# A change to a kernel

A Trainium2 kernel in Tile. Each change is traced through the code before it is run; then its result is given, and at the end why.

## The reference

~~~python
import jax, jax.numpy as jnp
from jax import lax
import numpy as np
D_MODEL = 2048
BATCH = 1
SEQ = 256
DEPTH = 2
CONV_CH = 512
CONV_K = 31
SC_CH = 512
SC_K = 3
N_HEADS = 12
HEAD_DIM = 64
ATT_W = N_HEADS * HEAD_DIM
DIL_GROUPS = ((128, 1), (512, 4), (2048, 16))
HEADS_PER_GROUP = N_HEADS // len(DIL_GROUPS)
ATT_OUT = HEADS_PER_GROUP * HEAD_DIM
Q_BLOCK = 64
N_BRANCH = 3
D_FF = -(-8 * D_MODEL // (3 * 256)) * 256
N_IN = 2 * CONV_CH + 3 * SC_CH + 3 * ATT_W + N_BRANCH * D_MODEL
NORM_EPS = 1e-6
LN_EPS = 1e-5
NEG = -1e30
kernel_name = "hybrid_gated_conformer_shortconv_dilated_alibi_encoder"
def rmsnorm(x, g):
    xf = x.astype(jnp.float32)
    y = xf * lax.rsqrt(jnp.mean(xf * xf, axis=-1, keepdims=True) + NORM_EPS)
    return (y * g.astype(jnp.float32)).astype(x.dtype)
def layernorm(x, g, b):
    xf = x.astype(jnp.float32)
    mu = jnp.mean(xf, axis=-1, keepdims=True)
    var = jnp.mean(jnp.square(xf - mu), axis=-1, keepdims=True)
    y = (xf - mu) * lax.rsqrt(var + LN_EPS)
    return (y * g.astype(jnp.float32) + b.astype(jnp.float32)).astype(x.dtype)
def depthwise_conv(x, w, pad):
    c = x.shape[-1]
    return lax.conv_general_dilated(
        x, w[:, None, :].astype(x.dtype), window_strides=(1,), padding=[(pad, pad)],
        dimension_numbers=("NWC", "WIO", "NWC"), feature_group_count=c)
def alibi_slopes(n):
    return (2.0 ** (-8.0 * np.arange(1, n + 1) / n)).astype(np.float32)
def dilated_window_attention(q, k, v, slopes, dilation, half):
    bt, s, h, dh = q.shape
    L = s // dilation
    nb = -(-L // Q_BLOCK)
    lp = nb * Q_BLOCK
    kb_len = Q_BLOCK + 2 * half
    def split(t):
        return t.reshape(bt, L, dilation, h, dh).transpose(0, 3, 2, 1, 4)
    qs, ks, vs = split(q), split(k), split(v)
    qs = jnp.pad(qs, ((0, 0), (0, 0), (0, 0), (0, lp - L), (0, 0)))
    pad_k = ((0, 0), (0, 0), (0, 0), (half, lp - L + half), (0, 0))
    ks = jnp.pad(ks, pad_k)
    vs = jnp.pad(vs, pad_k)
    idx = np.arange(nb)[:, None] * Q_BLOCK + np.arange(kb_len)[None, :]
    kb = jnp.take(ks, idx, axis=3)
    vb = jnp.take(vs, idx, axis=3)
    qb = qs.reshape(bt, h, dilation, nb, Q_BLOCK, dh)
    scores = jnp.einsum("bhrnqd,bhrnkd->bhrnqk", qb.astype(jnp.float32),
                        kb.astype(jnp.float32)) * (HEAD_DIM ** -0.5)
    rel = np.arange(kb_len)[None, :] - half - np.arange(Q_BLOCK)[:, None]
    kpos = idx - half
    valid = (np.abs(rel) <= half)[None] & ((kpos >= 0) & (kpos < L))[:, None, :]
    dist = (dilation * np.abs(rel)).astype(np.float32)
    bias = -slopes[:, None, None] * dist[None]
    scores = jnp.where(valid, scores + bias[:, None, None], NEG)
    lse = jax.nn.logsumexp(scores, axis=-1)
    p = jnp.exp(scores - lse[..., None])
    out = jnp.einsum("bhrnqk,bhrnkd->bhrnqd", p.astype(v.dtype), vb)
    out = out.reshape(bt, h, dilation, lp, dh)[:, :, :, :L]
    out = out.transpose(0, 3, 2, 1, 4).reshape(bt, s, h, dh)
    lse = lse.reshape(bt, h, dilation, lp)[..., :L].transpose(0, 3, 2, 1).reshape(bt, s, h)
    return out, lse
def mixture_dilated_attention(q, k, v):
    slopes_all = alibi_slopes(N_HEADS)
    outs, lses = [], []
    for g, (window, dilation) in enumerate(DIL_GROUPS):
        sl = slice(g * HEADS_PER_GROUP, (g + 1) * HEADS_PER_GROUP)
        half = window // (2 * dilation)
        o, l = dilated_window_attention(q[:, :, sl], k[:, :, sl], v[:, :, sl],
                                        slopes_all[sl], dilation, half)
        outs.append(o)
        lses.append(l)
    w = jax.nn.softmax(jnp.stack(lses, axis=0), axis=0)
    o = jnp.sum(w[..., None] * jnp.stack(outs, axis=0).astype(jnp.float32), axis=0)
    bt, s = q.shape[0], q.shape[1]
    return o.reshape(bt, s, ATT_OUT).astype(q.dtype)
def setup_inputs(seed: int = 0) -> dict:
    key = jax.random.key(seed)
    ks = jax.random.split(key, 20)
    def nrm(k, shape, fan_in):
        return jax.random.normal(k, shape, jnp.float32) * (fan_in ** -0.5)
    def gain(k, shape):
        return 1.0 + 0.02 * jax.random.normal(k, shape, jnp.float32)
    def small(k, shape):
        return 0.02 * jax.random.normal(k, shape, jnp.float32)
    return {
        "x": jax.random.normal(ks[0], (BATCH, SEQ, D_MODEL), jnp.float32),
        "norm1_g": gain(ks[1], (DEPTH, D_MODEL)),
        "w_in": nrm(ks[2], (DEPTH, D_MODEL, N_IN), D_MODEL),
        "b_gate": small(ks[3], (DEPTH, N_BRANCH * D_MODEL)),
        "conv_a_w": nrm(ks[4], (DEPTH, CONV_K, CONV_CH), CONV_K),
        "conv_a_b": small(ks[5], (DEPTH, CONV_CH)),
        "ln_a_g": gain(ks[6], (DEPTH, CONV_CH)),
        "ln_a_b": small(ks[7], (DEPTH, CONV_CH)),
        "w_a_out": nrm(ks[8], (DEPTH, CONV_CH, D_MODEL), CONV_CH),
        "conv_b_w": nrm(ks[9], (DEPTH, SC_K, SC_CH), SC_K),
        "w_b_out": nrm(ks[10], (DEPTH, SC_CH, D_MODEL), SC_CH),
        "w_c_out": nrm(ks[11], (DEPTH, ATT_OUT, D_MODEL), ATT_OUT),
        "w_o": nrm(ks[12], (DEPTH, D_MODEL, D_MODEL), D_MODEL),
        "norm2_g": gain(ks[13], (DEPTH, D_MODEL)),
        "w_ffn_gate": nrm(ks[14], (DEPTH, D_MODEL, D_FF), D_MODEL),
        "w_ffn_up": nrm(ks[15], (DEPTH, D_MODEL, D_FF), D_MODEL),
        "w_ffn_down": nrm(ks[16], (DEPTH, D_FF, D_MODEL), D_FF),
        "final_g": gain(ks[17], (D_MODEL,)),
    }
def reference(x, norm1_g, w_in, b_gate, conv_a_w, conv_a_b, ln_a_g, ln_a_b, w_a_out,
              conv_b_w, w_b_out, w_c_out, w_o, norm2_g, w_ffn_gate, w_ffn_up, w_ffn_down,
              final_g):
    bt, s, _ = x.shape
    cuts = np.cumsum([2 * CONV_CH, 3 * SC_CH, ATT_W, ATT_W, ATT_W]).tolist()
    for l in range(DEPTH):
        h = rmsnorm(x, norm1_g[l])
        z = jnp.einsum("bsd,dn->bsn", h, w_in[l])
        za, zb, zq, zk, zv, zg = jnp.split(z, cuts, axis=-1)
        a = za[..., :CONV_CH] * jax.nn.sigmoid(za[..., CONV_CH:])
        a = depthwise_conv(a, conv_a_w[l], CONV_K // 2) + conv_a_b[l]
        a = jax.nn.silu(layernorm(a, ln_a_g[l], ln_a_b[l]))
        y_a = jnp.einsum("bsc,cd->bsd", a, w_a_out[l])
        gb, gc, u = jnp.split(zb, 3, axis=-1)
        y_b = jnp.einsum("bsc,cd->bsd", gb * depthwise_conv(gc * u, conv_b_w[l], SC_K // 2),
                         w_b_out[l])
        q = zq.reshape(bt, s, N_HEADS, HEAD_DIM)
        k = zk.reshape(bt, s, N_HEADS, HEAD_DIM)
        v = zv.reshape(bt, s, N_HEADS, HEAD_DIM)
        y_c = jnp.einsum("bsc,cd->bsd", mixture_dilated_attention(q, k, v), w_c_out[l])
        g_a, g_b, g_c = jnp.split(jax.nn.sigmoid(zg + b_gate[l]), N_BRANCH, axis=-1)
        m = g_a * y_a + g_b * y_b + g_c * y_c
        x = x + jnp.einsum("bsd,de->bse", m, w_o[l])
        h2 = rmsnorm(x, norm2_g[l])
        f = jax.nn.silu(jnp.einsum("bsd,df->bsf", h2, w_ffn_gate[l])) * \
            jnp.einsum("bsd,df->bsf", h2, w_ffn_up[l])
        x = x + jnp.einsum("bsf,fd->bsd", f, w_ffn_down[l])
    return rmsnorm(x, final_g)
_drawn_inputs = setup_inputs
def setup_inputs(seed=0):
    import zlib
    import numpy as np
    out = dict(_drawn_inputs(seed))
    spreads = {}
    factors = {'b_gate': 8.0,
     'conv_a_b': 3.246,
     'ln_a_g': 5.185,
     'ln_a_b': 6.511,
     'norm2_g': 3.019,
     'final_g': 2.826}
    for name, (base, spread) in spreads.items():
        noise = np.random.default_rng([zlib.crc32(name.encode()), seed]).standard_normal(out[name].shape)
        drawn = base * np.exp(spread * noise) if base else spread * noise
        out[name] = __import__('jax').numpy.asarray(drawn.astype(out[name].dtype))
    for name, factor in factors.items():
        out[name] = (out[name] * factor).astype(out[name].dtype)
    return out
~~~

## The kernel

This version passes the check below.

~~~python
from collections import deque
from contextlib import ExitStack
import concourse.bass as bass
import concourse.tile as tile
from concourse import mybir
from concourse.masks import make_identity
from concourse._compat import with_exitstack
F32 = mybir.dt.float32
F32R = mybir.dt.float32r
I32 = mybir.dt.int32
AF = mybir.ActivationFunctionType
OP = mybir.AluOpType
AX = mybir.AxisListType
P = 128
S = 256
D = 2048
KD = D // P
DEPTH = 2
CC = 512
NCT = CC // P
CK = 31
PADA = CK // 2
NH = 12
DH = 64
NG = 3
HPG = NH // NG
DFF = 5632
NSEG = 4
FPS = DFF // P // NSEG
NGATE = 3
DIL = 4
CL = S // DIL
NEG = -1e30
EPS_RMS = 1e-6
EPS_LN = 1e-5
SLOPES = [2.0 ** (-8.0 * i / NH) for i in range(1, NH + 1)]
N_ZA, N_QK, N_ZB, N_GT = 8, 12, 12, 48
NT_IN = N_ZA + N_QK + N_ZB + N_GT
C_N1, C_N2, C_BG, C_CB, C_LG, C_LB = 0, 16, 32, 80, 84, 88
C_CW = 92
C_SW = C_CW + NCT * CK
NCST = C_SW + NCT * 3
@with_exitstack
def trunk(ctx, tc, xt, win, wv, wy, wo, wgu, wd, cst, fin, dist, out):
    nc = tc.nc
    cp = ctx.enter_context(tc.tile_pool(name="cp", bufs=1))
    xp = ctx.enter_context(tc.tile_pool(name="xp", bufs=1))
    t1 = ctx.enter_context(tc.tile_pool(name="t1", bufs=28))
    t2 = ctx.enter_context(tc.tile_pool(name="t2", bufs=45))
    vp = ctx.enter_context(tc.tile_pool(name="vp", bufs=1))
    rp = ctx.enter_context(tc.tile_pool(name="rp", bufs=2))
    wp = ctx.enter_context(tc.tile_pool(name="wp", bufs=3))
    pa = ctx.enter_context(tc.tile_pool(name="pa", bufs=5, space=bass.MemoryType.PSUM))
    px = ctx.enter_context(tc.tile_pool(name="px", bufs=3, space=bass.MemoryType.PSUM))
    def tile1(name):
        return t1.tile([P, S], F32, tag="t1", name=name)
    def tile2(name):
        return t2.tile([P, 2 * S], F32, tag="t2", name=name)
    def tile2r(name):
        return t2.tile([P, 2 * S], F32R, tag="t2", name=name)
    def acc(name):
        return pa.tile([P, 2 * S], F32, tag="acc", name=name)
    def aux(name):
        return px.tile([P, 512], F32, tag="aux", name=name)
    chunks = []
    for l in range(DEPTH):
        if l == 0:
            chunks += [(win[l, n, h], 1024) for h in range(2) for n in range(2)]
        for n in range(0 if l else 2, N_ZA + N_QK):
            chunks += [(win[l, n, h], 1024) for h in range(2)]
        for g in range(NG):
            chunks += [(wv[l, g, h], 1024) for h in range(4)]
        for n in range(N_ZA + N_QK, N_ZA + N_QK + N_ZB):
            chunks += [(win[l, n, h], 1024) for h in range(2)]
        for j in range(KD):
            for i in range(NGATE):
                n = N_ZA + N_QK + N_ZB + j * NGATE + i
                chunks += [(win[l, n, h], 1024) for h in range(2)]
            chunks += [(wy[l, n], 1280) for n in BRANCHES[j]]
        for n in range(KD):
            chunks += [(wo[l, n, h], 1024) for h in range(2)]
        for s in range(NSEG):
            for n in range(2 * FPS):
                chunks += [(wgu[l, s * 2 * FPS + n, h], 1024) for h in range(2)]
            for n in range(KD):
                chunks += [(wd[l, s * KD + n], FPS * P)]
    pieces = []
    for ci, (src, n) in enumerate(chunks):
        cut = [(0, n)] if n <= 1024 else [(0, n // 256 * 128), (n // 256 * 128, n)]
        pieces += [(ci, a, b) for a, b in cut]
    raws, split = {}, {}
    state = {"load": 0, "split": 0, "use": 0}
    AHEAD_LOAD, AHEAD_SPLIT = 2, 2
    def load_to(ci):
        while state["load"] < min(ci, len(chunks)):
            i = state["load"]
            src, n = chunks[i]
            raw = wp.tile([P, FPS * P], F32, tag="raw", name="raw")
            nc.sync.dma_start(raw[:, :n], src)
            raws[i] = raw
            state["load"] += 1
    def split_to(pi):
        while state["split"] < min(pi, len(pieces)):
            i = state["split"]
            ci, a, b = pieces[i]
            load_to(ci + 1)
            wh = wp.tile([P, 1024], F32R, tag="wh", name="wh")
            wl = wp.tile([P, 1024], F32R, tag="wl", name="wl")
            with tc.high_priority(SOONER if state["use"] else 0):
                nc.scalar.copy(wh[:, :b - a], raws[ci][:, a:b])
                nc.vector.tensor_sub(wl[:, :b - a], raws[ci][:, a:b], wh[:, :b - a].bitcast(F32))
            split[i] = (wh, wl)
            if b == chunks[ci][1]:
                del raws[ci]
            state["split"] += 1
    beside = deque()
    def some(us):
        while beside and us > 0:
            f, cost = beside.popleft()
            f()
            us -= cost
    def drain():
        some(1e9)
    def piece():
        i = state["use"]
        load_to(min(len(chunks), pieces[min(i + 1, len(pieces) - 1)][0] + AHEAD_LOAD))
        split_to(i + AHEAD_SPLIT)
        state["use"] += 1
        _, a, b = pieces[i]
        wh, wl = split.pop(i)
        return wh, wl, (b - a) // P
    def product(dst, xs, budget=0.9):
        k = 0
        while k < len(xs):
            wh, wl, nk = piece()
            for i in range(nk):
                c = slice(i * P, (i + 1) * P)
                x = xs[k]
                last = k == len(xs) - 1
                nc.tensor.matmul(dst, wh[:, c], x, start=k == 0, stop=False)
                nc.tensor.matmul(dst[:, :S], wl[:, c], x[:, :S], start=False, stop=last)
                k += 1
            some(budget)
        return dst
    def products(dsts, xs):
        k = 0
        while k < len(xs):
            ws = [piece() for _ in dsts]
            nk = ws[0][2]
            for i in range(nk):
                c = slice(i * P, (i + 1) * P)
                last = k == len(xs) - 1
                for dst, (wh, wl, _) in zip(dsts, ws):
                    nc.tensor.matmul(dst, wh[:, c], xs[k], start=k == 0, stop=False)
                    nc.tensor.matmul(dst[:, :S], wl[:, c], xs[k][:, :S], start=False, stop=last)
                k += 1
    def joined(z, ps, r=None):
        t = tile1("half")
        nc.scalar.copy(t, ps[:, S:])
        nc.vector.tensor_add(z, ps[:, :S], t)
        if r is not None:
            nc.vector.tensor_mul(z, z, r)
        return z
    first = cp.tile([P, KD], F32, name="first")
    nc.scalar.dma_start(first, cst[:, 0, C_N1:C_N1 + KD])
    x4 = [xp.tile([P, 4, S], F32, name=f"x{k}") for k in range(KD // 4)]
    x = [x4[k // 4][:, k % 4] for k in range(KD)]
    for a, b, n in LOADS:
        nc.sync.dma_start(x4[a // 4][:, a % 4:a % 4 + b - a], xt[:, a:b])
        load_to(n)
    csb = cp.tile([P, DEPTH, NCST], F32, name="csb")
    nc.gpsimd.dma_start(csb, cst)
    fsb = cp.tile([P, KD], F32, name="fsb")
    nc.gpsimd.dma_start(fsb, fin)
    dsb = cp.tile([P, 3 * S], F32, name="dsb")
    nc.gpsimd.dma_start(dsb, dist)
    ident = cp.tile([P, P], F32, name="ident")
    make_identity(nc, ident)
    ones = cp.tile([P, 1], F32, name="ones")
    nc.gpsimd.memset(ones, 1.0)
    on_c = cp.tile([P, P], F32, name="on_c")
    nc.gpsimd.memset(on_c, 1.0 / CC)
    apad = cp.tile([P, NCT, S + 2 * PADA], F32, name="apad")
    nc.gpsimd.memset(apad, 0.0)
    bpad = cp.tile([P, NCT, S + 2], F32, name="bpad")
    nc.gpsimd.memset(bpad, 0.0)
    def by_time(a):
        return a.rearrange("p (i c) -> p c i", c=DIL)
    def by_class(a):
        return a.rearrange("p (c i) -> p c i", c=DIL)
    class Norm:
        def __init__(self, gs):
            self.gs = gs
            self.n = 0
            self.xs = [None] * KD
            self.later = []
        def take(self, k):
            xs = self.xs[k] = tile2r("xs")
            g = self.gs[k]
            nc.scalar.activation(xs[:, :S], x[k], AF.Copy, scale=g)
            nc.vector.scalar_tensor_tensor(xs[:, S:], x[k], g, xs[:, :S].bitcast(F32), op0=OP.mult, op1=OP.subtract)
        def square(self, k):
            sq = tile1("sq")
            nc.scalar.activation(sq, x[k], AF.Square)
            if self.n < KD - 1:
                if self.n == 0:
                    self.sums = [sq]
                else:
                    nc.gpsimd.tensor_add(self.sums[0], self.sums[0], sq)
            else:
                self.sums.append(sq)
            self.n += 1
        def finish(self):
            self.r = inv_root(self.sums, D, EPS_RMS, "r")
        def scaled(self, k):
            t = tile1("xr")
            nc.gpsimd.tensor_mul(t, x[k], self.r)
            xs = tile2r("xs")
            g = self.gs[k]
            nc.scalar.activation(xs[:, :S], t, AF.Copy, scale=g)
            nc.vector.scalar_tensor_tensor(xs[:, S:], t, g, xs[:, :S].bitcast(F32), op0=OP.mult, op1=OP.subtract)
            self.later.append(xs)
            if k == KD - 1:
                self.xs = self.later
    def inv_root(sums, n, eps, name):
        return by_column(token_root(sums, n, eps), name)
    def token_root(sums, n, eps):
        ps = aux("ms")
        for b in range(2):
            for i, t in enumerate(sums):
                nc.tensor.matmul(ps[:, b:b + 1], t[:, b * P:(b + 1) * P], ones, start=i == 0, stop=i == len(sums) - 1)
        w = rp.tile([P, 8], F32, tag="root", name="root")
        v, y, t = w[:, 0:2], w[:, 2:4], w[:, 4:6]
        nc.vector.tensor_scalar(v, ps[:, 0:2], 1.0 / n, eps, op0=OP.mult, op1=OP.add)
        nc.vector.tensor_scalar(y.bitcast(I32), v.bitcast(I32), -0.5, float(0x5F3759DF), op0=OP.mult, op1=OP.add)
        nc.vector.tensor_scalar_mul(v, v, -0.5)
        for _ in range(3):
            nc.vector.tensor_mul(t, y, y)
            nc.vector.tensor_mul(t, t, v)
            nc.vector.scalar_tensor_tensor(y, t, 1.5, y, op0=OP.add, op1=OP.mult)
        return y
    def by_column(y, name):
        rows = aux("rows")[:, :S]
        for b in range(2):
            nc.tensor.matmul(rows[:, b * P:(b + 1) * P], y[:, b:b + 1].to_broadcast([P, P]), ident, start=True, stop=True)
        r = rp.tile([P, S], F32, tag=name, name=name)
        nc.vector.tensor_copy(r, rows)
        return r
    def halves(dst, src):
        nc.scalar.copy(dst[:, :S], src)
        nc.vector.tensor_sub(dst[:, S:], src, dst[:, :S].bitcast(F32))
    norm = Norm([first[:, k:k + 1] for k in range(KD)])
    norm.take(0)
    split_to(2)
    for k in range(1, KD):
        norm.take(k)
    sq4 = []
    for i in range(KD // 4):
        sq4.append(t2.tile([P, 4, S], F32, tag="sq4", bufs=2, name="sq4"))
        nc.scalar.activation(sq4[i], x4[i], AF.Square)
        if i:
            nc.gpsimd.tensor_add(sq4[0], sq4[0], sq4[i])
    norm.sums = [sq4[0][:, i] for i in range(4)]
    waiting, fin_x = [], []
    def early(n, at, then):
        waiting.append(then)
        if n >= at:
            if n == at:
                norm.finish()
            for f in waiting:
                f(norm.r if n < EARLY else None)
            waiting.clear()
            if at < n < EARLY:
                a, b = ((n - at - i) * KD // (EARLY - 1 - at) for i in (1, 0))
                for k in range(a, b):
                    norm.scaled(k)
    for l in range(DEPTH):
        c = lambda i, l=l: csb[:, l, i:i + 1]
        glu = []
        def glu_take(i, ps, r):
            glu.append(joined(tile1("z"), ps, r))
            if i % 2:
                z1, z2 = glu[-2:]
                nc.scalar.activation(z2, z2, AF.Sigmoid)
                nc.vector.tensor_mul(by_time(apad[:, i // 2, PADA:PADA + S]), by_class(z1), by_class(z2))
        for i in range(2 * NCT):
            if l == 0 and i < 2:
                if i == 0:
                    two = [acc("za") for _ in range(2)]
                    products(two, norm.xs)
                ps = two[i]
            else:
                ps = product(acc("za"), norm.xs)
            early(i, 0 if l else 2, lambda r, i=i, ps=ps: glu_take(i, ps, r))
        h = norm.xs
        ac = [None] * NCT
        asp = [None] * NCT
        def conv_first(i):
            ac[i] = tile1("ac")
            nc.vector.tensor_scalar(ac[i], apad[:, i, 0:S], c(C_CW + i * CK), c(C_CB + i), op0=OP.mult, op1=OP.add)
        def conv_tap(i, k):
            nc.vector.scalar_tensor_tensor(ac[i], apad[:, i, k:k + S], c(C_CW + i * CK + k), ac[i], op0=OP.mult, op1=OP.add)
        lnv = {}
        def ln_sum(xs):
            t = tile1("lns")
            nc.gpsimd.tensor_add(t, xs[0], xs[1])
            nc.gpsimd.tensor_add(t, t, xs[2])
            nc.gpsimd.tensor_add(t, t, xs[3])
            lnv["s"] = t
        def ln_mean():
            mu = aux("mu")[:, :S]
            nc.tensor.matmul(mu, on_c, lnv["s"], start=True, stop=True)
            sq = []
            for i in range(NCT):
                nc.vector.tensor_sub(ac[i], ac[i], mu)
                sq.append(tile1("lsq"))
                nc.scalar.activation(sq[i], ac[i], AF.Square)
            ln_sum(sq)
        def ln_var():
            lnv["y"] = token_root([lnv["s"]], CC, EPS_LN)
        def ln_rows():
            lnv["r"] = by_column(lnv["y"], "lr")
        def rest():
            pass
        def ln_out(i):
            y = tile1("y")
            nc.vector.tensor_mul(by_class(y), by_time(ac[i]), by_time(lnv["r"]))
            nc.scalar.activation(y, y, AF.Silu, scale=c(C_LG + i), bias=c(C_LB + i))
            asp[i] = tile2r("asp")
            halves(asp[i], y)
        for i in range(NCT):
            beside.append((lambda i=i: conv_first(i), 0.3))
            for k in range(1, CK):
                beside.append((lambda i=i, k=k: conv_tap(i, k), 0.33))
        beside.append((lambda: ln_sum(ac), 2))
        beside.append((rest, 2))
        beside.append((ln_mean, 2))
        beside.append((rest, 2))
        beside.append((ln_var, 2))
        beside.append((ln_rows, 2))
        for i in range(NCT):
            beside.append((lambda i=i: ln_out(i), 0.7))
        q, kk = [], []
        for dst in (q, kk):
            for i in range(N_QK // 2):
                ps = product(acc("qk"), h)
                z = joined(tile1("qk"), ps)
                if dst is q:
                    nc.gpsimd.tensor_scalar_mul(z, z, DH ** -0.5)
                dst.append(z)
        v = [[None] * 2 for _ in range(NG)]
        for g in range(NG):
            pv = [acc("v")[:, :S] for _ in range(2)]
            k = 0
            while k < KD:
                wh, wl, nk = piece()
                for i in range(nk // 2):
                    w = slice(i * S, (i + 1) * S)
                    for b in range(2):
                        hi = h[k][:, b * P:(b + 1) * P]
                        lo = h[k][:, S + b * P:S + (b + 1) * P]
                        nc.tensor.matmul(pv[b], hi, wh[:, w], start=k == 0, stop=False)
                        nc.tensor.matmul(pv[b], lo, wh[:, w], start=False, stop=False)
                        nc.tensor.matmul(pv[b], hi, wl[:, w], start=False, stop=k == KD - 1)
                    k += 1
                some(0.9)
            for b in range(2):
                v[g][b] = vp.tile([P, S], F32, tag=f"v{g}{b}", name="v")
                nc.scalar.copy(v[g][b], pv[b])
        csp = [None] * 2
        def att_scores(s, b, st):
            ps = aux("sc")
            sc = st["sc"] = tile2("sc")
            po = (s % 2) * DH
            for g in range(NG):
                t = (g * HPG + s) // 2
                a, n = (0, S) if g == 0 else (S + (g - 1) * P, P)
                keys = slice(0, S) if g == 0 else slice(b * P, (b + 1) * P)
                nc.tensor.matmul(ps[:, a:a + n], q[t][po:po + DH, b * P:(b + 1) * P], kk[t][po:po + DH, keys], start=True, stop=True)
            for g in range(NG):
                a, n = (0, S) if g == 0 else (S + (g - 1) * P, P)
                d = dsb[:, b * S:(b + 1) * S] if g == 0 else dsb[:, 2 * S + (g - 1) * P:2 * S + g * P]
                nc.vector.scalar_tensor_tensor(sc[:, a:a + n], d, SLOPES[g * HPG + s], ps[:, a:a + n], op0=OP.mult, op1=OP.add)
            m = st["m"] = rp.tile([P, 4], F32, tag="m", bufs=3, name="m")
            nc.vector.reduce_max(m[:, 0:1], sc, axis=AX.X)
            nc.vector.tensor_scalar_mul(m[:, 1:2], m[:, 0:1], -1.0)
        def att_soft(s, b, st):
            sc, m = st["sc"], st["m"]
            nc.scalar.activation(sc, sc, AF.Exp, bias=m[:, 1:2], accum_out=m[:, 2:3])
            nc.vector.reciprocal(m[:, 3:4], m[:, 2:3])
            nc.vector.tensor_scalar_mul(sc, sc, m[:, 3:4])
        def att_turn(s, b, st):
            pt_ps = aux("pt")
            for i in range(4):
                nc.tensor.transpose(pt_ps[:, i * P:(i + 1) * P], st["sc"][:, i * P:(i + 1) * P], ident)
            st["pt"] = tile2("pt")
            nc.scalar.copy(st["pt"], pt_ps)
        def att_out(s, b, st):
            po = (s % 2) * DH
            o = aux("o")[po:po + DH, :P]
            vs = [v[0][0], v[0][1], v[1][b], v[2][b]]
            for i in range(4):
                nc.tensor.matmul(o, vs[i][:, s * DH:(s + 1) * DH], st["pt"][:, i * P:(i + 1) * P], start=i == 0, stop=i == 3)
            if csp[s // 2] is None:
                csp[s // 2] = tile2r("csp")
            hi = csp[s // 2][po:po + DH, b * P:(b + 1) * P]
            lo = csp[s // 2][po:po + DH, S + b * P:S + (b + 1) * P]
            nc.scalar.copy(hi, o)
            nc.vector.tensor_sub(lo, o, hi.bitcast(F32))
        units = [(s, b, {}) for s in range(HPG) for b in range(2)]
        steps = [(att_out, 0.4), (att_turn, 0.0), (att_soft, 0.6), (att_scores, 1.5)]
        for n in range(len(units) + len(steps) - 1):
            for i, (f, cost) in enumerate(steps):
                u = n - (len(steps) - 1 - i)
                if 0 <= u < len(units):
                    beside.append((lambda f=f, u=units[u]: f(*u), cost))
        bsp = [None] * NCT
        for i in range(NCT):
            zs = []
            for part in range(3):
                zs.append(joined(tile1("zb"), product(acc("zb"), h)))
            zc, zu, zg = zs
            nc.vector.tensor_mul(by_time(bpad[:, i, 1:1 + S]), by_class(zc), by_class(zu))
            nc.vector.tensor_scalar_mul(zc, bpad[:, i, 0:S], c(C_SW + i * 3))
            for k in range(1, 3):
                nc.vector.scalar_tensor_tensor(zc, bpad[:, i, k:k + S], c(C_SW + i * 3 + k), zc, op0=OP.mult, op1=OP.add)
            nc.vector.tensor_mul(by_class(zu), by_class(zg), by_time(zc))
            bsp[i] = tile2r("bsp")
            halves(bsp[i], zu)
        gates, m = {}, []
        def branch(j):
            ys = asp + bsp + csp
            pab, pc = acc("yab"), acc("yc")[:, :S]
            dsts = [pab[:, :S]] * 4 + [pab[:, S:]] * 4 + [pc] * 2
            first, final = (0, 4, 8), (3, 7, 9)
            k = 0
            while k < 10:
                wh, wl, nk = piece()
                for i in range(nk):
                    w = slice(i * P, (i + 1) * P)
                    nc.tensor.matmul(dsts[k], wh[:, w], ys[k][:, :S], start=k in first, stop=False)
                    nc.tensor.matmul(dsts[k], wh[:, w], ys[k][:, S:], start=False, stop=False)
                    nc.tensor.matmul(dsts[k], wl[:, w], ys[k][:, :S], start=False, stop=k in final)
                    k += 1
            ga, gb, gc = gates.pop(j)
            nc.vector.tensor_mul(ga, ga, pab[:, :S])
            nc.vector.tensor_mul(gb, gb, pab[:, S:])
            nc.vector.tensor_mul(gc, gc, pc)
            nc.vector.tensor_add(ga, ga, gb)
            nc.vector.tensor_add(ga, ga, gc)
            mj = tile2r("mj")
            halves(mj, ga)
            m.append(mj)
        for j in range(KD):
            gs = []
            for i in range(NGATE):
                z = joined(tile1("gt"), product(acc("gate"), h))
                nc.scalar.activation(z, z, AF.Sigmoid, bias=c(C_BG + i * KD + j))
                gs.append(z)
            gates[j] = gs
            if j == LAG:
                drain()
            for n in BRANCHES[j]:
                branch(n)
        norm = Norm([c(C_N2 + k) for k in range(KD)])
        for k in range(KD):
            ps = product(acc("wo"), m)
            nc.vector.tensor_add(x[k], x[k], ps[:, :S])
            nc.vector.tensor_add(x[k], x[k], ps[:, S:])
            norm.square(k)
            norm.take(k)
        for s in range(NSEG):
            f, gu = [], []
            def fgu_take(i, ps, r):
                gu.append(joined(tile1("fgu"), ps, r))
                if i % 2 == 0:
                    nc.scalar.activation(gu[i], gu[i], AF.Silu)
                else:
                    nc.vector.tensor_mul(gu[i], gu[i - 1], gu[i])
                    f.append(tile2r("fs"))
                    halves(f[i // 2], gu[i])
            for n in range(2 * FPS):
                ps = product(acc("fgu"), norm.xs)
                if s == 0 and n < EARLY:
                    early(n, 0, lambda r, n=n, ps=ps: fgu_take(n, ps, r))
                else:
                    fgu_take(n, ps, None)
            if s == NSEG - 1:
                norm = Norm([csb[:, l + 1, C_N1 + k:C_N1 + k + 1] for k in range(KD)] if l + 1 < DEPTH else None)
            for k in range(KD):
                ps = product(acc("fd"), f)
                nc.vector.tensor_add(x[k], x[k], ps[:, :S])
                nc.vector.tensor_add(x[k], x[k], ps[:, S:])
                if s == NSEG - 1:
                    norm.square(k)
                    if l + 1 < DEPTH:
                        norm.take(k)
                    else:
                        fin_x.append(tile1("xg"))
                        nc.scalar.activation(fin_x[k], x[k], AF.Copy, scale=fsb[:, k:k + 1])
    norm.finish()
    for k in range(KD):
        xg = fin_x[k]
        (nc.gpsimd if k % 4 == 3 else nc.vector).tensor_mul(xg, xg, norm.r)
        (nc.sync if k % 2 else nc.scalar).dma_start(out[:, k], xg)
LAG = 4
BRANCHES = [[] for _ in range(LAG)] + [[0], [1], [2], [3], [4], [5], [6, 7], [8, 9], [10, 11], [12, 13], [14], [15]]
LOADS = [(0, 1, 1), (1, 2, 2), (2, 4, 2), (4, 8, 2), (8, 12, 3), (12, 16, 3)]
EARLY = 6
SOONER = 200
def _layout(i):
    import numpy as np
    A = np.ascontiguousarray
    a = {}
    xt = np.asarray(i["x"])[0].reshape(CL, DIL, D).transpose(2, 1, 0).reshape(KD, P, S)
    a["xt"] = A(xt.transpose(1, 0, 2))
    w = np.asarray(i["w_in"]).reshape(DEPTH, KD, P, -1, P)
    za = [t for n in range(NCT) for t in (n, NCT + n)]
    o = 2 * NCT
    zb = [o + part * NCT + n for n in range(NCT) for part in (1, 2, 0)]
    o += 3 * NCT
    qk = list(range(o, o + N_QK))
    ov = (o + N_QK) * P
    o += N_QK + N_QK // 2
    gt = [o + b * KD + j for j in range(KD) for b in range(NGATE)]
    def tiles(w, parts):
        L, K, _, N, _ = w.shape
        return A(w.transpose(0, 3, 2, 1, 4).reshape(L, N, P, parts, -1).transpose(0, 1, 3, 2, 4))
    a["win"] = tiles(w[:, :, :, za + qk + zb + gt], 2)
    wv = np.asarray(i["w_in"])[:, :, ov:ov + NH * DH].reshape(DEPTH, KD, P, NG, S)
    a["wv"] = tiles(wv, 4)
    wy = np.concatenate([np.asarray(i[n]) for n in ("w_a_out", "w_b_out", "w_c_out")], axis=1)
    a["wy"] = tiles(wy.reshape(DEPTH, 10, P, KD, P), 1)[:, :, 0]
    a["wo"] = tiles(np.asarray(i["w_o"]).reshape(DEPTH, KD, P, KD, P), 2)
    gu = np.stack([np.asarray(i[n]).reshape(DEPTH, KD, P, DFF // P, P) for n in ("w_ffn_gate", "w_ffn_up")], axis=4)
    a["wgu"] = tiles(gu.reshape(DEPTH, KD, P, 2 * DFF // P, P), 2)
    wd = np.asarray(i["w_ffn_down"]).reshape(DEPTH * NSEG, FPS, P, KD, P)
    a["wd"] = tiles(wd, 1).reshape(DEPTH, NSEG * KD, P, FPS * P)
    cst = np.zeros((P, DEPTH, NCST), np.float32)
    col = lambda v: np.asarray(v).reshape(DEPTH, -1, P).transpose(2, 0, 1)
    cst[:, :, C_N1:C_N1 + KD] = col(i["norm1_g"])
    cst[:, :, C_N2:C_N2 + KD] = col(i["norm2_g"])
    cst[:, :, C_BG:C_BG + NGATE * KD] = col(i["b_gate"])
    cst[:, :, C_CB:C_CB + NCT] = col(i["conv_a_b"])
    cst[:, :, C_LG:C_LG + NCT] = col(i["ln_a_g"])
    cst[:, :, C_LB:C_LB + NCT] = col(i["ln_a_b"])
    taps = lambda v: np.asarray(v).reshape(DEPTH, -1, NCT, P).transpose(3, 0, 2, 1).reshape(P, DEPTH, -1)
    cst[:, :, C_CW:C_SW] = taps(i["conv_a_w"])
    cst[:, :, C_SW:] = taps(i["conv_b_w"])
    a["cst"] = cst
    a["fin"] = A(np.asarray(i["final_g"]).reshape(KD, P).T)
    n = np.arange(S)
    t = DIL * (n % CL) + n // CL
    far = np.abs(t[:, None] - t[None, :])
    d = []
    for window, dil in ((128, 1), (512, 4), (2048, 16)):
        half = window // (2 * dil)
        ok = (far % dil == 0) & (far <= half * dil)
        d.append(np.where(ok, -far.astype(np.float32), np.float32(NEG)).astype(np.float32))
    a["dist"] = A(np.concatenate([d[0][:P], d[0][P:], d[1][:P, :P], d[2][:P, :P]], axis=1))
    return a
_INS = ["xt", "win", "wv", "wy", "wo", "wgu", "wd", "cst", "fin", "dist"]
def kernel(**inputs):
    import numpy as np
    import concourse.bacc as bacc
    from concourse.bass_utils import run_bass_kernel_spmd
    a = _layout(inputs)
    nc = bacc.Bacc("TRN2", target_bir_lowering=False, num_devices=1)
    args = [nc.dram_tensor(f"in_{n}", a[n].shape, F32, kind="ExternalInput").ap() for n in _INS]
    args.append(nc.dram_tensor("out_y", (P, KD, S), F32, kind="ExternalOutput").ap())
    with tile.TileContext(nc) as tc:
        trunk(tc, *args)
    r = run_bass_kernel_spmd(nc, [{f"in_{n}": a[n] for n in _INS}], core_ids=[0])
    y = np.asarray(r.results[0]["out_y"]).transpose(1, 0, 2).reshape(D, DIL, CL)
    return np.ascontiguousarray(y.transpose(2, 1, 0).reshape(1, S, D))
~~~

## The check

Each version is built for the chip and then run in the instruction-level simulator with its race detector on. The run must end, and the outputs must be finite and agree with the reference within bounds. A version can fail by a data race, a semaphore race, a deadlock, NaN or inf, wrong values, a read of memory that it has not written, or a refusal by the build. The simulator fills memory that was never written with NaN and refuses most reads of bytes that still belong to an earlier tile. Tile gives a tile its slot at its first write; tiles of one tag take their slots in the order in which the code first writes them, while other ready work may be reordered; a deadlock over slots is found when the kernel is built.

## Change 1, to the kernel above

~~~diff
--- before.py
+++ after.py
@@ -88,6 +88,7 @@
     for ci, (src, n) in enumerate(chunks):
         cut = [(0, n)] if n <= 1024 else [(0, n // 256 * 128), (n // 256 * 128, n)]
         pieces += [(ci, a, b) for a, b in cut]
+    pieces[:2] = [(ci, a, b) for a, b in ((0, 256), (256, 1024)) for ci in range(2)]
     raws, split = {}, {}
     state = {"load": 0, "split": 0, "use": 0}
     AHEAD_LOAD, AHEAD_SPLIT = 2, 2
@@ -210,8 +211,6 @@
             else:
                 self.sums.append(sq)
             self.n += 1
-        def finish(self):
-            self.r = inv_root(self.sums, D, EPS_RMS, "r")
         def scaled(self, k):
             t = tile1("xr")
             nc.gpsimd.tensor_mul(t, x[k], self.r)
@@ -222,8 +221,6 @@
             self.later.append(xs)
             if k == KD - 1:
                 self.xs = self.later
-    def inv_root(sums, n, eps, name):
-        return by_column(token_root(sums, n, eps), name)
     def token_root(sums, n, eps):
         ps = aux("ms")
         for b in range(2):
@@ -239,10 +236,12 @@
             nc.vector.tensor_mul(t, t, v)
             nc.vector.scalar_tensor_tensor(y, t, 1.5, y, op0=OP.add, op1=OP.mult)
         return y
-    def by_column(y, name):
+    def by_column(y, name, copy=True):
         rows = aux("rows")[:, :S]
         for b in range(2):
             nc.tensor.matmul(rows[:, b * P:(b + 1) * P], y[:, b:b + 1].to_broadcast([P, P]), ident, start=True, stop=True)
+        if not copy:
+            return rows
         r = rp.tile([P, S], F32, tag=name, name=name)
         nc.vector.tensor_copy(r, rows)
         return r
@@ -254,26 +253,24 @@
     split_to(2)
     for k in range(1, KD):
         norm.take(k)
-    sq4 = []
-    for i in range(KD // 4):
-        sq4.append(t2.tile([P, 4, S], F32, tag="sq4", bufs=2, name="sq4"))
-        nc.scalar.activation(sq4[i], x4[i], AF.Square)
-        if i:
-            nc.gpsimd.tensor_add(sq4[0], sq4[0], sq4[i])
-    norm.sums = [sq4[0][:, i] for i in range(4)]
     waiting, fin_x = [], []
     def early(n, at, then):
-        waiting.append(then)
-        if n >= at:
+        if n >= EARLY:
+            then(None)
+        elif n < at or not hasattr(norm, "r"):
+            waiting.append(then)
             if n == at:
-                norm.finish()
-            for f in waiting:
-                f(norm.r if n < EARLY else None)
-            waiting.clear()
-            if at < n < EARLY:
-                a, b = ((n - at - i) * KD // (EARLY - 1 - at) for i in (1, 0))
-                for k in range(a, b):
-                    norm.scaled(k)
+                y = token_root(norm.sums, D, EPS_RMS)
+                beside.append((lambda: known(y), 1))
+                for k in range(KD):
+                    beside.append((lambda k=k: norm.scaled(k), 0.9 * 2 * (EARLY - at - 2) / KD))
+        else:
+            then(norm.r)
+    def known(y):
+        norm.r = by_column(y, "r")
+        for f in waiting:
+            f(norm.r)
+        waiting.clear()
     for l in range(DEPTH):
         c = lambda i, l=l: csb[:, l, i:i + 1]
         glu = []
@@ -288,6 +285,13 @@
                 if i == 0:
                     two = [acc("za") for _ in range(2)]
                     products(two, norm.xs)
+                    sq4 = []
+                    for a in range(KD // 4):
+                        sq4.append(t2.tile([P, 4, S], F32, tag="sq4", bufs=2, name="sq4"))
+                        nc.scalar.activation(sq4[a], x4[a], AF.Square)
+                        if a:
+                            nc.gpsimd.tensor_add(sq4[0], sq4[0], sq4[a])
+                    norm.sums = [sq4[0][:, i] for i in range(4)]
                 ps = two[i]
             else:
                 ps = product(acc("za"), norm.xs)
@@ -337,6 +341,7 @@
         beside.append((ln_mean, 2))
         beside.append((rest, 2))
         beside.append((ln_var, 2))
+        beside.append((rest, 2))
         beside.append((ln_rows, 2))
         for i in range(NCT):
             beside.append((lambda i=i: ln_out(i), 0.7))
@@ -429,6 +434,9 @@
             halves(bsp[i], zu)
         gates, m = {}, []
         def branch(j):
+            with tc.high_priority(SOONER if j == KD - 1 else 0):
+                branch_out(j, branch_products())
+        def branch_products():
             ys = asp + bsp + csp
             pab, pc = acc("yab"), acc("yc")[:, :S]
             dsts = [pab[:, :S]] * 4 + [pab[:, S:]] * 4 + [pc] * 2
@@ -442,6 +450,9 @@
                     nc.tensor.matmul(dsts[k], wh[:, w], ys[k][:, S:], start=False, stop=False)
                     nc.tensor.matmul(dsts[k], wl[:, w], ys[k][:, :S], start=False, stop=k in final)
                     k += 1
+            return pab, pc
+        def branch_out(j, ps):
+            pab, pc = ps
             ga, gb, gc = gates.pop(j)
             nc.vector.tensor_mul(ga, ga, pab[:, :S])
             nc.vector.tensor_mul(gb, gb, pab[:, S:])
@@ -481,10 +492,11 @@
                     halves(f[i // 2], gu[i])
             for n in range(2 * FPS):
                 ps = product(acc("fgu"), norm.xs)
-                if s == 0 and n < EARLY:
+                if s == 0:
                     early(n, 0, lambda r, n=n, ps=ps: fgu_take(n, ps, r))
                 else:
-                    fgu_take(n, ps, None)
+                    with tc.high_priority(SOONER if n >= 2 * FPS - 2 else 0):
+                        fgu_take(n, ps, None)
             if s == NSEG - 1:
                 norm = Norm([csb[:, l + 1, C_N1 + k:C_N1 + k + 1] for k in range(KD)] if l + 1 < DEPTH else None)
             for k in range(KD):
@@ -498,15 +510,20 @@
                     else:
                         fin_x.append(tile1("xg"))
                         nc.scalar.activation(fin_x[k], x[k], AF.Copy, scale=fsb[:, k:k + 1])
-    norm.finish()
+    rows = by_column(token_root(norm.sums, D, EPS_RMS), "r", copy=False)
+    r = rp.tile([P, S], F32, tag="r", name="r")
+    nc.scalar.copy(r, rows)
     for k in range(KD):
         xg = fin_x[k]
-        (nc.gpsimd if k % 4 == 3 else nc.vector).tensor_mul(xg, xg, norm.r)
+        if k % 4 == 3 or k == 8:
+            nc.gpsimd.tensor_mul(xg, xg, r)
+        else:
+            nc.vector.tensor_mul(xg, xg, rows)
         (nc.sync if k % 2 else nc.scalar).dma_start(out[:, k], xg)
 LAG = 4
 BRANCHES = [[] for _ in range(LAG)] + [[0], [1], [2], [3], [4], [5], [6, 7], [8, 9], [10, 11], [12, 13], [14], [15]]
 LOADS = [(0, 1, 1), (1, 2, 2), (2, 4, 2), (4, 8, 2), (8, 12, 3), (12, 16, 3)]
-EARLY = 6
+EARLY = 8
 SOONER = 200
 def _layout(i):
     import numpy as np
~~~

### Trace

1. The diff, in order.
 - `pieces[:2] = [...]` recuts chunks 0 and 1 into four pieces (tags `wh`, `wl`, `raw`).
 - `finish` and `inv_root` go. `by_column` gains `copy=False`, which returns the `aux` PSUM view.
 - The `sq4` squares move behind `products(two, norm.xs)`.
 - `early` is rewritten. It queues `known` and sixteen `norm.scaled` calls on `beside`.
 - One more `rest` goes in front of `ln_rows`.
 - `branch` is split in two, with `high_priority` when j is 15.
 - In the FFN, every n of segment 0 calls `early`. In later segments the last two takes get priority.
 - The tail multiplies by `rows` from PSUM on VectorE and by `r` on GpSimd.
 - `EARLY` goes from 6 to 8.

2. Pieces. The comprehension gives (0,0,256), (1,0,256), (0,256,1024), (1,256,1024). `products` takes two at a time: nk=2 for k=0,1, then nk=6 for k=2..7, then chunks 2 and 3 for k=8..15. `split_to` copies `[a:b]` into `wh[:, :b - a]`, so local columns `i*P` match. Is `raws[0]` deleted too soon? `if b == chunks[ci][1]` is false for b=256 and true for the third piece, its last reader.

3. Raw slots (3). LOADS brings in chunks 0..2. `piece()` with use=1 asks for `pieces[2][0] + 2` = 2 chunks, a no-op. With use=3 it asks for 4, so chunk 3 takes chunk 0's slot after pieces 0 and 2 have been traced. With use=4, chunk 4 takes chunk 1's slot after pieces 1 and 3. The three `wh` slots hold i, i+1 and i+2, and piece i+3 is traced after the matmuls of i. No slot cycle appears.

4. `sq4`. `norm.sums` is assigned at i=0, and its first reader is `token_root(norm.sums, ...)` at i=2. sq4[0] keeps one slot while sq4[1..3] pass through the other, each read by the GpSimd add before the next takes it. GpSimd sees only SBUF here.

5. Names. `inv_root` and `finish` have no callers left: `early`, `known` and the tail use `token_root` and `by_column`. `hasattr(norm, "r")` is false on each new `Norm`. `known` only sets an attribute, so `norm` is not rebound there.

6. Layer 0 projection, at=2. Takes 0, 1 and 2 are put in `waiting`. At i=2 the queue receives `known` (cost 1) and 16 calls costing 0.9*2*(8-2-2)/16 = 0.45 each. Each product has two pieces, and `some(0.9)` runs after each.
 - i=3: the first call runs `known`, the second scaled 0,1.
 - i=4: 2..5. i=5: 6..9. i=6: 10..13.
 - i=7: the first call runs 14,15.
 0.9-0.45-0.45 is exactly 0, so two run per call. `self.xs = self.later` happens inside product 7, which still holds the old list as `xs`. So take 7 with `norm.r` is right, and `h = norm.xs` afterwards is the scaled list. Four `acc` banks are live at most before `known`, out of 5. The t2 tag holds 16+16 of 45 tiles.

7. Does the same count hold for at=0, in the FFN? At n=0 the cost is 0.9*2*(8-0-2)/16 = 0.675. `beside` was emptied by `drain()` at j == LAG, and nothing was queued since. `some` is `while beside and us > 0: ... us -= cost`. From 0.9, one call leaves 0.225, which is still above 0, so a second runs. Two run per call, not 1.33, and the overdraft of 0.45 is not carried, since `us` is a local argument.
 - n=1: the first call runs `known` (0.9-1 < 0); the second runs scaled 0,1.
 - n=2: 2..5. n=3: 6..9. n=4: 10..13.
 - n=5: the first call runs 14,15, and k == KD-1 sets `self.xs = self.later`.
 Product 5 keeps the old list, and its take with `norm.r` is right.

8. n=6: `product(acc("fgu"), norm.xs)` now reads the list holding x*r*g. Then `early(6, 0, ...)`: is n >= EARLY? 6 >= 8 is false. Is n < at, or r missing? Both are false. The `else` runs `then(norm.r)`, and `joined` does `nc.vector.tensor_mul(z, z, r)`. The factor r is applied twice. n=7 goes the same way; n=8 gets `then(None)` and is right. The old code tied the last `scaled` to n = EARLY-1 by its index arithmetic; the new code ties it to the cost budget, which runs out two products early.

9. Layer 1 projection uses `early(i, 0 if l else 2, ...)`, so at=0 with the same cost. Tiles 6 and 7 (the value and gate of GLU channel group 3) also receive r twice, which feeds `apad[:, 3]`, the convolution and the layer norm over all 512 channels.

10. Size. r is 1/rms of x per token. After the first mixing, x has gained m @ w_o, where branch a enters through a silu of a layer norm with gain about 5.2, so the rms is clearly above 1 and r perhaps about a half. Gate and up tile 3 of segment 0 (128 of 5632 features) are each scaled by that, in both layers, so their `fs` falls to roughly a quarter. With norm2_g about 3, the FFN output is a large part of x. An error of several percent is to be expected, beside arithmetic built from fp32 hi/lo splits, plus the wrong GLU group in layer 1. All values stay finite.

11. Remaining places. The extra `rest` only delays `ln_rows`; `drain()` still runs before `branch(0)`. Priority on branch 15 leaves its PSUM groups alone: k=4 starts the right half after the left has ended at k=3, which fits the bank-wide bit clearing described on the Trainium skill's PSUM page. First writes within a tag keep their order, so no slot cycle shows.

12. Tail. `nc.vector.tensor_mul(xg, xg, rows)` has one PSUM input, within the VectorE limit of one on that same page. `nc.scalar.copy(r, rows)` reads the same bank, and Tile orders same-bank pairs of two engines. GpSimd reads `r` in SBUF. Legal.

13. Weighing. Nothing found would stop the build or the run, and no unordered access was found. The double r at n=6,7 is fixed by trace-time Python, so it occurs on every schedule: in both FFNs and in layer 1's projection. The forecast is finite but wrong outputs.

Verdict before the run: it gives wrong values (chance of passing: 4 in 100).

### Result

The version gave wrong values.

~~~text
output 0 (1, 256, 2048): relative error 2.250e-01 (under 2e-2 is asked for); farthest at (0, 134, 774): 2.0841782093048096 for -1.1911348104476929
~~~

## Trying a fix

Steps 7 to 9 found it: the list is swapped in product 5, while `if n >= EARLY` withholds r only from 8 on. The relative error 2.250e-01 (bound 2e-2), farthest at (0, 134, 774), fits r entering twice at 6 and 7. A repair must follow the swap itself.

~~~diff
--- before.py
+++ after.py
@@ -196,4 +196,5 @@
             self.xs = [None] * KD
             self.later = []
+            self.done = False
         def take(self, k):
             xs = self.xs[k] = tile2r("xs")
@@ -256,5 +257,5 @@
     waiting, fin_x = [], []
     def early(n, at, then):
-        if n >= EARLY:
+        if norm.done:
             then(None)
         elif n < at or not hasattr(norm, "r"):
@@ -267,4 +268,5 @@
         else:
             then(norm.r)
+        norm.done = norm.xs is norm.later
     def known(y):
         norm.r = by_column(y, "r")
~~~

`early` runs after its product, so `norm.done` turns true after the product in which the list was swapped: that one still gets r, the next gets None. With at=0 takes 6 and 7 lose the second factor; with at=2 the swap stays in product 7, so nothing changes. No tile or instruction is added, and two multiplications per norm go. The risk left is another value error hidden under 2.250e-01; steps 2 to 6 and 12 hold on a recount. Chance of passing: 93 in 100.

The patched version passed the check.

The run confirms that dropping the second r brings the outputs within bounds, though not on a chip. The patch cures the fault: `norm.done` follows the swap, adds no ordering and gives up nothing of the change. With at=0 the queue still ends in product 5. "A repair must follow the swap itself" is too strict: a fixed bound that withheld r from n = 6 on where at=0, and from 8 on where at=2, would also match these counts. "two multiplications per norm go" holds only for the three norms with at=0. "steps 2 to 6 and 12 hold" overlooks step 5: `known` also runs `waiting`.

## Why change 1 failed

The factor r may enter once, through the operand list or through the take, so the take must drop r from the first product that reads the scaled list on, neither earlier nor later. The code alone supplies this rule. Before the change the last `scaled` ran by index at n = `EARLY` - 1, so the bound and the swap could not part. A chip would compute the same wrong products, as the doubled factor is traced into the program.

The trace in hindsight. The forecast was right. Steps 7 and 8 decided it, and their counts hold on recount. Step 9 rightly adds layer 1's projection.

Step 5 is false in "`known` only sets an attribute": it also runs every entry of `waiting` with `norm.r` and clears the list. The conclusion that `norm` is not rebound stands.

Step 10's "several percent" was low: the result shows 22.5 percent. Its "perhaps about a half" and "roughly a quarter" were guesses. The patched version, which changes only when r is withheld, passes, so the doubled factor accounts for the failure against the bound.

To carry over. When work that swaps an operand list moves from a fixed loop index to a cost-budgeted queue, count in which product the last queued call runs, and compare it with the index at which the matching scale factor is dropped.
